# A change to a kernel

A Trainium2 kernel in raw Bass. Each change is traced through the code before it is run; then its result is given, and at the end why.

## The inputs

From the reference program:

~~~python
D_MODEL = 1024
BATCH = 1
SEQ = 256
DEPTH = 2
PLE_DIM = 256
D_FF = 2752
M_HEADS = 4
M_HEAD_DIM = 256
M_WIDTH = M_HEADS * M_HEAD_DIM
M_CHUNK = 64
CONV_K = 4
A_Q_HEADS = 16
A_KV_HEADS = 4
A_HEAD_DIM = 64
A_GROUP = A_Q_HEADS // A_KV_HEADS
A_WIDTH = A_Q_HEADS * A_HEAD_DIM
A_KV_WIDTH = A_KV_HEADS * A_HEAD_DIM
WINDOW = 128
A_BLOCK = 128
EPS = 1e-6
N_IN = 4 * M_WIDTH + 2 * M_HEADS + A_WIDTH + 2 * A_KV_WIDTH + 2 * D_MODEL
D_MIX = D_MODEL
A_DIM = D_MIX // 4
A_GROUPS = 4
A_CHUNK = 128
B_HEAD_DIM = 128
B_DIM = D_MIX // 2
B_HEADS = B_DIM // B_HEAD_DIM
B_CONV = 4
B_CHUNK = 64
C_HEAD_DIM = 64
C_DIM = D_MIX - A_DIM - B_DIM
C_HEADS = C_DIM // C_HEAD_DIM
C_CONFIGS = ((128, 1), (512, 4), (2048, 16))
C_QBLOCK = 128
ROPE_THETA = 10000.0
IN_SIZES = (A_DIM, A_DIM, 3 * B_DIM, B_DIM, B_HEADS, B_HEADS, C_DIM, C_DIM, C_DIM)
D_IN = sum(IN_SIZES)
D_FF_2 = ((8 * D_MODEL // 3 + 127) // 128) * 128
N_EXPERTS = 8
TOP_K = 2
N_DENSE = (DEPTH + 1) // 2
def setup_inputs(seed=0):
    out = dict(first_inputs(seed))
    for name, value in second_inputs(seed + 1).items():
        if name != "x":
            out[name + "_2"] = value
    return out
def setup_inputs(seed=0):
    import zlib
    import numpy as np
    out = dict(_drawn_inputs(seed))
    spreads = {}
    factors = {'ffn1_norm': 2.697,
     'm_conv_b': 8.0,
     'm_igate_b': 46.714,
     'm_out_norm': 3.387,
     'a_q_norm': 8.0,
     'a_k_norm': 6.312,
     'a_sinks': 31.293,
     'ple_norm': 4.234,
     'a_ln_g_2': 26.464,
     'a_ln_b_2': 25.271,
     'a_bs_2': 22.019,
     'b_norm_g_2': 7.558}
    for name, (base, spread) in spreads.items():
        noise = np.random.default_rng([zlib.crc32(name.encode()), seed]).standard_normal(out[name].shape)
        drawn = base * np.exp(spread * noise) if base else spread * noise
        out[name] = __import__('jax').numpy.asarray(drawn.astype(out[name].dtype))
    for name, factor in factors.items():
        out[name] = (out[name] * factor).astype(out[name].dtype)
    return out
~~~

## The kernel

This version passes the check below. Parts that the changes do not touch are left out, as marked.

~~~python
from contextlib import ExitStack, contextmanager
import numpy as np
import concourse.bass as bass
from concourse import mybir
F32 = mybir.dt.float32
F32R = mybir.dt.float32r
U32 = mybir.dt.uint32
ALU = mybir.AluOpType
ACT = mybir.ActivationFunctionType
AX = mybir.AxisListType
P = 128
T = 256
D = 1024
KT = D // P
# ... lines 15 to 24 left out
CHUNKS = 11
# ... lines 26 to 72 left out
ORDER = (0, 2, 1, 3, 4, 5)
VISITS = len(ORDER)
SLOTS = (256, 192, 128, 128, 128, 128, 64, 64)
BLOCKS = tuple(2 if SLOTS[r] > P else 1 for r in ORDER)
STEPS = VISITS * CHUNKS
HALF = P // 2
PACKED = tuple(SLOTS[r] == P + HALF for r in ORDER)
SPARE = EXPERTS
SPILLS = (1, 2, 6)
# ... lines 82 to 88 stand in the diff
            return host, k - host * CHUNKS
    return None, None
def halves(k):
    host, s = host_step(k)
    if host is None:
        return None, None, None
    n = len(LIGHT[host])
# ... lines 96 to 99 left out
def split_turn(host):
    return host is not None and len(LIGHT[host]) == 1
def light_of(host, v):
    return v // CHUNKS, v % CHUNKS
def sets_before(i):
    return i + sum(len(ranks) - (host == i) for host, ranks in LIGHT.items() if host <= i)
# ... lines 106 to 116 left out
        host, one, two = halves(k)
# ... lines 118 to 143 left out
SMALL_W = KT * GATES
# ... lines 145 to 161 left out
    one = np.zeros((P, N_CONST), np.float32)
# ... lines 163 to 211 left out
    def next(self, name, k=1):
        return self.at(name, self.add(("seen", name), k))
    def one(self, name):
        self.add(("made", name))
        return 1
# ... lines 217 to 226 left out
        for who in ("act_unit", "dve_unit"):
# ... lines 228 to 243 left out
def build(nc, stream, experts, x_t, p_t, params, rows_w, small_w, const, const2, gmlp_w, out, layers1=LAYERS, layers2=LAYERS):
# ... lines 245 to 249 left out
    with ctx:
# ... lines 251 to 259 left out
        S = {name: ctx.enter_context(nc.semaphore(name)) for name in SEMS}
# ... lines 261 to 267 left out
        swr = sb("swr", SMALL_W)
        swh = sb("swh", SMALL_W, F32R)
# ... lines 270 to 275 left out
        MIXW = 17936
        mix, mix_r = sb2("mix", MIXW)
# ... lines 278 to 287 left out
        x2v = x2[:, :].rearrange("p (s k t) -> p s k t", s=2, k=KT)
# ... lines 289 to 294 left out
        def asf(ap):
            return ap.bitcast(F32)
        def c1(name, rows=P, first=0, width=None):
            o, w = CONST[name]
            return con[0:rows, o + first:o + first + (width or w)]
# ... lines 300 to 373 left out
        slots = cut(T, at=11168)
        ring = [raw[:, r * SLAB:(r + 1) * SLAB] for r in range(RAW)] + [cut(SLAB, at=r * SLAB) for r in range(3)]
        ring_r = [raw_r[:, r * SLAB:(r + 1) * SLAB] for r in range(RAW)] + [mix_r[:, r * SLAB:(r + 1) * SLAB] for r in range(3)]
        RING = len(ring)
        def place(m):
            return m % RAW if m < n_dense else (m - n_dense) % RING
        def raw_at(m):
            return ring[place(m)]
        def lo_at(m):
            return ring_r[place(m)]
# ... lines 384 to 391 left out
        oh = mix_r[:, 10624:11136]
        oht = mix_r[:, 11648:13184]
        yh, yl = mix_r[:, 13184:15232], mix_r[:, 15232:17280]
        th, tl = gain_r[:, :].rearrange("p (b d) -> p b d", b=2), ht_r[:, :].rearrange("p (b d) -> p b d", b=2)
        perm = cut(32, at=11136)
# ... lines 397 to 410 stand in the diff
        spare_id = extra[:, 20:21]
        def weight(r, t):
            return spare_of[:, t:t + 1] if r == SPARE else perm[:, 8 * t + r:8 * t + r + 1]
        def position(r, t):
            return spare_of[:, 2 + t:3 + t] if r == SPARE else perm[:, 16 + 8 * t + r:17 + 8 * t + r]
# ... lines 416 to 480 left out
        def _(pe):
            c = Count(pe, n_dense)
            owner = {}
            def mm(out, lhs, rhs, start, stop):
                return pe.matmul(out, lhs, rhs, start=start, stop=stop, skip_group_check=True)
# ... lines 486 to 489 left out
            def unit(who, freed_by):
                k = c.get(who + "_unit")
                c.add(who + "_unit")
                if (who, k % 2) in owner:
                    name, v = owner[who, k % 2]
                    pe.wait_ge(S[name], c.at(name, v))
                owner[who, k % 2] = (freed_by, c.add(("frees", freed_by)))
                return bank_of[who][:, k % 2, :]
# ... lines 498 to 518 left out
            def project_tokens(who, freed_by, turned=None):
                bank = unit(who, freed_by)
                h, l = slab()
                for m in range(2):
                    if turned is not None:
                        if m:
                            turn_block(turned, 1)
                        pe.wait_ge(S["x2_ready"], c.next("x2_ready", 2))
# ... lines 527 to 559 left out
            def by_halves(bank, x, k, w, first, width, start, stop):
                h, l = w
                both = x[:, 0, k, P:2 * P]
                mm(bank, both, h[:, first:first + width], start, False)
                return mm(bank, both, l[:, first:first + width], False, stop)
            def turn_block(src, b):
                for dh in range(2):
# ... lines 567 to 571 left out
                    m.then_inc(S["t_full"], 1)
# ... lines 573 to 595 left out
            def ffn(src, chunks, then, at, last=WIDE):
                def gate_up(k):
                    w = [slab(), None]
                    for b in range(2):
                        bank = unit("act", "h_mul")
                        for i in range(KT):
                            if k == 0 and i % 4 == 0:
                                pe.wait_ge(S["x2_ready"], c.next("x2_ready"))
# ... lines 604 to 616 left out
                def turn(k):
# ... lines 618 to 624 left out
                    m.then_inc(S["t_full"], 1)
# ... lines 626 to 636 left out
            def moe():
# ... lines 638 to 641 left out
                def gate_up(k):
                    i = k // CHUNKS
                    w = [slab(), None]
                    for b in range(BLOCKS[i]):
# ... lines 646 to 649 left out
                        for f in range(KT):
                            if k % CHUNKS == 0 and b == 0 and f % (4 // BLOCKS[i]) == 0:
                                pe.wait_ge(S["x2_ready"], c.next("x2_ready"))
# ... lines 653 to 663 left out
                def turn(k, who):
# ... lines 665 to 673 left out
                    m.then_inc(S["t_full"], 1)
                def down(k):
# ... lines 676 to 678 left out
                    for b in range(BLOCKS[i]):
                        for dh in range(2):
                            if k % CHUNKS == 0 and i and b < BLOCKS[i - 1]:
                                pe.wait_ge(S["y_out"], c.at("y_out", taken(i - 1) + 2 * b + dh + 1))
                            for f in range(2):
                                first, last = k % CHUNKS == 0 and f == 0, k % CHUNKS == CHUNKS - 1 and f == 1
                                if b and PACKED[i]:
                                    m = by_halves(acc[:, 2 * b + dh, :], h2v[:, k % 2], f, w, f * D + dh * 512, 512, first, last)
                                else:
                                    m = by_tokens(acc[:, 2 * b + dh, :], h2v[:, k % 2], f, b, w, f * D + dh * 512, 512, first, last)
# ... lines 689 to 691 left out
                def scatter(i, t, dh, bank):
                    if t == 0 and dh == 0:
                        pe.wait_ge(S["y_out"], c.at("y_out", taken(i + 1)))
                    for b in range(BLOCKS[i]):
                        o = (i % 3) * 512 + b * T + t * P
                        f = slice(b * D + dh * 512, b * D + (dh + 1) * 512)
                        mm(bank, oht[:, o:o + P], yh[:, f], b == 0, False)
                        m = mm(bank, oht[:, o:o + P], yl[:, f], False, b == BLOCKS[i] - 1)
                    m.then_inc(S["sc_full"], 1)
                def turn_onehot(i, who):
                    pe.wait_ge(S["oh_ready"], c.next("oh_ready"))
# ... lines 703 to 710 stand in the diff
                    per = 512 // n
                    bank = unit(who, "x2_ready")
                    for j in range(per):
                        for t in range(2):
                            f = slice((g * per + j) * P, (g * per + j + 1) * P)
# ... lines 716 to 740 stand in the diff
                        for f in range(KT // 2):
                            both, o = x[:, half * KT // 2 + f, :], slice(f * 512, (f + 1) * 512)
                            mm(bank, both, h[:, o], half == 0 and f == 0, False)
                            m = mm(bank, both, l[:, o], False, half == 1 and f == KT // 2 - 1)
                        m.then_inc(S["slab_used"], 1)
                def light_turn(who):
                    pe.wait_ge(S["l_mul"], c.next("l_mul"))
                    bank = unit(who, "l_ready")
                    for f in range(2):
                        m = pe.transpose(bank[:, f * HALF:(f + 1) * HALF], hfL[:, f * P:(f + 1) * P], c1("ident", HALF, 0, HALF))
                    m.then_inc(S["t_full"], 1)
                def light_down(host, v):
# ... lines 753 to 758 left out
                    for dh in range(2):
                        for f in range(2):
                            o = slice(f * D + dh * 512, f * D + (dh + 1) * 512)
# ... lines 762 to 769 left out
                def light_middle(host, v, who):
                    if 1 <= v <= CHUNKS * len(LIGHT[host]):
                        light_turn(who)
                def light_last(host, v):
                    if v < CHUNKS * len(LIGHT[host]):
                        light_gate_up(host, v)
                def light_scatter(host, q, t, dh, bank):
                    if t == 0 and dh == 0:
                        pe.wait_ge(S["l_y_out"], c.next("l_y_out", 2))
                    _, turned, (high, low) = light_home(host, q)
                    f = slice(dh * 512, (dh + 1) * 512)
                    mm(bank, turned[:, t * P:(t + 1) * P], high[:, f], True, False)
                    mm(bank, turned[:, t * P:(t + 1) * P], low[:, f], False, True).then_inc(S["sc_full"], 1)
                def movers(k, i, at, who):
                    if i + 1 < VISITS and at == TURN:
                        turn_onehot(i + 1, who)
                    if 1 <= i < VISITS and SCATTER <= at < SCATTER + 4:
                        scatter(i - 1, (at - SCATTER) // 2, (at - SCATTER) % 2, unit(who, "sc_done"))
# ... lines 788 to 797 stand in the diff
                sums = {}
                turn_onehot(0, "dve")
                pe.wait_ge(S["th_lo"], c.next("th_lo", 2))
# ... lines 801 to 841 left out
            def layer1(l):
# ... lines 843 to 856 left out
                def scores1(g, b):
# ... lines 858 to 860 left out
                    for hh in range(4):
                        half = hh % 2
# ... lines 863 to 885 left out
                def head_turned(i, who):
# ... lines 887 to 892 left out
                    m.then_inc(S["t_full"], 1)
# ... lines 894 to 926 left out
                mm(bank, c1("blk"), sqa[:, 0:512], True, True).then_inc(S["act_full"], 1)
# ... lines 928 to 998 left out
                pe.wait_ge(S["x2_ready"], c.next("x2_ready", 4))
# ... lines 1000 to 1037 left out
            def layer2(l):
# ... lines 1039 to 1060 left out
                def turned(src, ch):
# ... lines 1062 to 1068 left out
                def turn_out(ch):
# ... lines 1070 to 1074 left out
                    m.then_inc(S["t_full"], 1)
                first = c.get("dve_unit")
                assert first % 2 == 0 and c.get("act_unit") % 2 == 0
                pe.wait_ge(S["x2_ready"], c.next("x2_ready", 4))
# ... lines 1079 to 1107 left out
                for pair in range(2):
                    broadcast(unit("act", "bc_ready"), pair, 2 * T).then_inc(S["act_full"], 1)
# ... lines 1110 to 1233 left out
            def logits(t):
                pe.wait_ge(S["x2_ready"], c.next("x2_ready", 2))
                for k in range(KT):
                    o = k * EXPERTS
                    hi, lo = (x2v[:, j, k, t * P:(t + 1) * P] for j in range(2))
# ... lines 1239 to 1261 left out
        def _(act):
            c = Count(act, n_dense)
            go = nc.scalar.activation
            def ahead(to):
                for m in c.due(to + SPLIT - 3):
                    d = m % SPLIT
                    act.wait_ge(*arrived(m))
                    if m >= SPLIT:
                        act.wait_ge(S["slab_used"], c.at("slab_used", m - SPLIT + 1))
                    go(wh[:, d * SLAB:(d + 1) * SLAB], raw_at(m), ACT.Copy).then_inc(S["hi_done"], c.one("hi_done"))
# ... lines 1272 to 1287 left out
            def load_small(j):
                act.dma_start(swr[:, :], small_w[j]).then_inc(S["sw_in"], 16)
            def split_small():
                j = c.add("small") - 1
                act.wait_ge(S["sw_in"], c.at("sw_in", 16 * (j + 1)))
                go(swh[:, 0:SMALL_W], swr[:, :], ACT.Copy).then_inc(S["sw_hi"], c.one("sw_hi"))
            def x_hi(b):
                for dh in range(2):
                    act.wait_ge(S["t_full"], c.next("t_full"))
                    go(x2v[:, 0, 4 * dh:4 * dh + 4, b * P:(b + 1) * P],
                       dveb[:, dh, :].rearrange("p (k t) -> p k t", k=4), ACT.Copy).then_inc(S["x_hi"], c.one("x_hi"))
# ... lines 1299 to 1336 left out
            def ffn(chunks, scaled, beside=None, last=WIDE, then=None):
# ... lines 1338 to 1343 left out
                for k in range(chunks + 2):
# ... lines 1345 to 1362 left out
                    if 1 <= k <= chunks:
                        act.wait_ge(S["t_full"], c.next("t_full"))
# ... lines 1365 to 1375 left out
            def moe():
                def spare(who):
                    return bank_of[who][:, (c.add(who + "_unit") - 1) % 2, :]
                def oht_copy(i, who):
                    bank = spare(who)
                    act.wait_ge(S["t_full"], c.next("t_full"))
                    n = BLOCKS[i] * T
                    go(oht[:, (i % 3) * 512:(i % 3) * 512 + n], bank[:, 0:n],
                       ACT.Copy).then_inc(S["oht_ready"], c.one("oht_ready"))
                def slots_hi(i, g, who):
                    n = BLOCKS[i] * P
                    per = 512 // n
                    x = x2v if i % 2 == 0 else mx3
# ... lines 1389 to 1401 stand in the diff
                    go(light_home(host, q)[1], bank[:, 0:T], ACT.Copy).then_inc(S["oht_ready"], c.one("oht_ready"))
                def light_lower(full):
                    bank = spare("act")
# ... lines 1405 to 1408 left out
                    go(foldL, bank[HALF:P, :], ACT.Copy).then_inc(S["half_out"], c.one("half_out"))
# ... lines 1410 to 1412 left out
                def light_hi(who):
                    bank = spare(who)
                    act.wait_ge(S["t_full"], c.next("t_full"))
                    go(hL[:, :, 0:HALF], bank[:, 0:P].rearrange("p (f t) -> p f t", f=2),
                       ACT.Copy).then_inc(S["h_hi"], c.one("h_hi"))
                def light_y_hi(host, q, full):
                    high = light_home(host, q)[2][0]
# ... lines 1420 to 1439 left out
                def light_middle(host, v, who):
                    if 1 <= v <= CHUNKS * len(LIGHT[host]):
                        light_hi(who)
                def light_last(host, v, n):
                    if v < CHUNKS * len(LIGHT[host]):
# ... lines 1445 to 1451 left out
                def movers(k, i, at, who):
                    if i + 1 < VISITS and at == TURN:
                        oht_copy(i + 1, who)
                    if 1 <= i < VISITS and SCATTER <= at < SCATTER + 4:
                        c.add(who + "_unit")
# ... lines 1457 to 1464 stand in the diff
                                c.add(who + "_unit")
                def silu(k, b, full):
                    u = c.add("act_unit") - 1
# ... lines 1468 to 1474 left out
                    if b and PACKED[k // CHUNKS]:
                        go(fold, actb[HALF:P, u % 2, :], ACT.Copy).then_inc(S["half_out"], c.one("half_out"))
                        ahead(n + 4)
                        act.wait_ge(S["half_sum"], c.next("half_sum"))
                        go(SIL[c.block][0:HALF, o:o + T], fold[:, 0:T],
# ... lines 1480 to 1497 left out
                for k in range(STEPS + 2):
# ... lines 1499 to 1509 left out
                    if k < STEPS:
                        n += 2
                    if one is not None:
# ... lines 1513 to 1519 stand in the diff
                        w = BLOCKS[(k - 1) // CHUNKS] * P - (HALF if PACKED[(k - 1) // CHUNKS] else 0)
                        act.wait_ge(S["t_full"], c.next("t_full"))
                        go(h2v[:, (k - 1) % 2, 0, :, 0:w], bank.rearrange("p (f t) -> p f t", f=2)[:, :, 0:w],
# ... lines 1523 to 1563 left out
            def layer1(l):
# ... lines 1565 to 1664 left out
                def head_hi(i, bank):
                    act.wait_ge(S["t_full"], c.next("t_full"))
# ... lines 1667 to 1834 left out
            def layer2(l):
# ... lines 1836 to 1876 left out
                def out_hi(ch):
                    act.wait_ge(S["t_full"], c.next("t_full"))
# ... lines 1879 to 1979 left out
                if l == LAYERS - 1:
                    for b in range(2):
                        go(th[:, b, :], ht3[:, b, :], ACT.Copy).then_inc(S["th_hi"], c.one("th_hi"))
# ... lines 1983 to 2008 left out
        def _(dve):
            c = Count(dve, n_dense)
            V = nc.vector
            TT, STT, TS = V.tensor_tensor, V.scalar_tensor_tensor, V.tensor_scalar
            def ahead(to):
                for m in c.due(to + SPLIT - 3):
                    d = m % SPLIT * SLAB
                    dve.wait_ge(S["hi_done"], c.at("hi_done", m + 1))
                    TT(lo_at(m), raw_at(m), asf(wh[:, d:d + SLAB]),
                       ALU.subtract).then_inc(S["lo_done"], c.one("lo_done"))
# ... lines 2019 to 2022 left out
            def first_half():
# ... lines 2024 to 2026 left out
                TT(lo_at(m)[:, 0:h], raw_at(m)[:, 0:h], asf(wh[:, d:d + h]),
                   ALU.subtract).then_inc(S["half_lo"], c.one("half_lo"))
            def second_half():
# ... lines 2030 to 2032 left out
                TT(lo_at(m)[:, h:SLAB], raw_at(m)[:, h:SLAB], asf(wh[:, d + h:d + SLAB]),
                   ALU.subtract).then_inc(S["lo_done"], c.one("lo_done"))
# ... lines 2035 to 2045 left out
            def split(dst, src, done, which=slice(None)):
                hi, lo = dst
                V.tensor_copy(hi, src).then_inc(S["dve_step"], c.one("dve_step"))
                dve.wait_ge(S["dve_step"], c.own("dve_step"))
                TT(lo, src, asf(hi), ALU.subtract).then_inc(S[done], c.one(done))
            def split_small():
                j = c.add("small") - 1
                dve.wait_ge(S["sw_hi"], c.at("sw_hi", j + 1))
                TT(swl[:, 0:SMALL_W], swr[:, :], asf(swh[:, 0:SMALL_W]), ALU.subtract).then_inc(S["sw_ready"], c.one("sw_ready"))
# ... lines 2055 to 2058 left out
            def x_lo(b):
                for dh in range(2):
                    dve.wait_ge(S["x_hi"], c.next("x_hi"))
                    k = slice(4 * dh, 4 * dh + 4)
                    o = slice(b * P, (b + 1) * P)
                    TT(x2v[:, 1, k, o], dveb[:, dh, :].rearrange("p (k t) -> p k t", k=4), asf(x2v[:, 0, k, o]),
                       ALU.subtract).then_inc(S["x2_ready"], c.one("x2_ready"))
# ... lines 2066 to 2155 left out
            def ffn(chunks, up_scale, beside=None, last=WIDE):
# ... lines 2157 to 2160 left out
                for k in range(chunks + 2):
# ... lines 2162 to 2170 left out
                    if 1 <= k <= chunks:
                        dve.wait_ge(S["h_hi"], c.next("h_hi"))
                        TT(h2v[:, (k - 1) % 2, 1], dveb[:, (k - 1) % 2, :].rearrange("p (f t) -> p f t", f=2),
                           asf(h2v[:, (k - 1) % 2, 0]), ALU.subtract).then_inc(S["h_ready"], c.one("h_ready"))
# ... lines 2175 to 2182 left out
            def moe():
                def onehot(i):
                    n = BLOCKS[i] * P
                    r = ORDER[i]
                    for t in range(2):
                        w = P + HALF if PACKED[i] else n
# ... lines 2189 to 2204 stand in the diff
                        op.then_inc(S["dve_step"], c.one("dve_step"))
                        dve.wait_ge(S["dve_step"], c.own("dve_step"))
                    key, wh_is, idf = rt[:, 0:8], rt[:, 128:192], rt[:, 16:24]
                    byrank, ranked, parts = rt[:, 24:32], rt[:, 512:576], rt[:, 576:608]
# ... lines 2209 to 2211 left out
                    step(TT(of8(ranked), of8(wh_is), key.unsqueeze(1).to_broadcast([P, 8, 8]), ALU.mult))
# ... lines 2213 to 2215 left out
                    for r in SPILLS[:2]:
                        last = TS(chosen[:, r:r + 1], byrank[:, r:r + 1], 8.0 * SLOTS[r], None, ALU.is_gt)
# ... lines 2218 to 2220 left out
                    step(TS(rest, rest, -1.0, 1.0, ALU.mult, ALU.add))
                    past = rt[:, 608:640]
                    four = lambda t: t.rearrange("p (s a) -> p s a", s=4)
                    again = lambda t, n: t.unsqueeze(1).to_broadcast([P, n, 8])
                    V.tensor_copy(past[:, 0:16], perm[:, 0:16])
                    TT(past[:, 16:32].rearrange("p (s a) -> p s a", s=2), perm[:, 16:32].rearrange("p (s a) -> p s a", s=2),
                       again(cap, 2), ALU.subtract)
                    step(TT(ranked[:, 0:8], idf, chosen, ALU.mult))
                    step(TT(four(parts), four(past), again(chosen, 4), ALU.mult))
# ... lines 2230 to 2232 left out
                def spare(who):
                    return bank_of[who][:, (c.add(who + "_unit") - 1) % 2, :]
                def slots_lo(i, g, who):
                    n = BLOCKS[i] * P
                    per = 512 // n
                    x = x2v if i % 2 == 0 else mx3
                    bank = spare(who)
                    dve.wait_ge(S["x_hi"], c.next("x_hi"))
                    b = bank.rearrange("p (k t) -> p k t", k=per)
                    hi, lo = x[:, 0, g * per:(g + 1) * per], x[:, 1, g * per:(g + 1) * per]
# ... lines 2243 to 2256 stand in the diff
                    TT(foldL, foldL, bank[0:HALF, :], ALU.add).then_inc(S["half_sum"], c.one("half_sum"))
                def light_mul():
                    dve.wait_ge(S["half_sum"], c.own("half_sum"))
                    dve.wait_ge(S["sil_ready"], c.next("sil_ready"))
                    TT(hfL, foldL[:, T:2 * T], silL, ALU.mult).then_inc(S["l_mul"], c.one("l_mul"))
                def light_lo(who):
                    bank = spare(who)
                    dve.wait_ge(S["h_hi"], c.next("h_hi"))
                    TT(hL[:, :, HALF:P], bank[:, 0:P].rearrange("p (f t) -> p f t", f=2), asf(hL[:, :, 0:HALF]),
                       ALU.subtract).then_inc(S["l_ready"], c.one("l_ready"))
                def light_y_lo(host, q):
                    high, low = light_home(host, q)[2]
                    for dh in range(2):
                        f = slice(dh * 512, (dh + 1) * 512)
                        dve.wait_ge(S["y_hi"], c.next("y_hi"))
                        TT(low[:, f], dveb[:, sums[dh], :], asf(high[:, f]), ALU.subtract).then_inc(S["l_y_out"], c.one("l_y_out"))
# ... lines 2273 to 2285 left out
                def light_middle(host, v, who):
                    if 1 <= v <= CHUNKS * len(LIGHT[host]):
                        light_lo(who)
                def light_last(host, v, n):
                    if v < CHUNKS * len(LIGHT[host]):
# ... lines 2291 to 2297 left out
                def movers(k, i, at, who):
# ... lines 2299 to 2302 left out
                    if 1 <= i < VISITS and SCATTER <= at < SCATTER + 4:
                        p = at - SCATTER
                        add_up(ORDER[i - 1], sets_before(i - 1), p // 2, p % 2, spare(who))
                    for host, ranks in LIGHT.items():
# ... lines 2307 to 2314 stand in the diff
                                nth = sets_before(host) + (1 if q == len(ranks) - 1 else -1)
                                add_up(ranks[q], nth, p // 2, p % 2, spare(who))
                def mul(k, b):
                    u = c.add("act_unit") - 1
                    o = (k % 2) * 512 + b * T
                    if b and PACKED[k // CHUNKS]:
                        dve.wait_ge(S["half_out"], c.next("half_out"))
                        TT(fold, fold, actb[0:HALF, u % 2, :], ALU.add).then_inc(S["half_sum"], c.one("half_sum"))
# ... lines 2323 to 2325 left out
                        TT(HF[c.block][0:HALF, o:o + T], fold[:, T:2 * T], SIL[c.block][0:HALF, o:o + T],
# ... lines 2327 to 2350 left out
                ahead(first + 2)
                n = first
                for k in range(STEPS + 2):
# ... lines 2354 to 2363 stand in the diff
                        mul(k, 1)
                        ahead(n + 4)
                    elif k < STEPS:
# ... lines 2367 to 2370 left out
                    if k == 0:
                        spill()
                    if one is not None:
# ... lines 2374 to 2380 stand in the diff
                        w = P if packed else BLOCKS[(k - 1) // CHUNKS] * P
                        b2 = spare(who).rearrange("p (f t) -> p f t", f=2)
                        dve.wait_ge(S["h_hi"], c.next("h_hi"))
                        hi, lo = h2v[:, (k - 1) % 2, 0], h2v[:, (k - 1) % 2, 1]
                        last = TT(lo[:, :, 0:w], b2[:, :, 0:w], asf(hi[:, :, 0:w]), ALU.subtract)
                        if packed:
                            last = TT(hi[:, :, P + HALF:T], b2[:, :, P:P + HALF], asf(hi[:, :, P:P + HALF]), ALU.subtract)
# ... lines 2388 to 2398 left out
                    if k >= 2 and (k - 2) % CHUNKS == CHUNKS - 1:
                        for b in range(BLOCKS[(k - 2) // CHUNKS]):
                            for dh in range(2):
                                f = slice(b * D + dh * 512, b * D + (dh + 1) * 512)
                                dve.wait_ge(S["y_hi"], c.next("y_hi"))
                                TT(yl[:, f], acc[:, 2 * b + dh, :], asf(yh[:, f]), ALU.subtract).then_inc(S["y_out"], c.one("y_out"))
# ... lines 2405 to 2433 left out
            def layer1(l):
# ... lines 2435 to 2530 left out
                TS(ig, b[0:4, 0:T], prm("m_igate_b", l, rows=4), None, ALU.add).then_inc(S["dve_free"], c.one("dve_free"))
# ... lines 2532 to 2591 left out
                def heads_lo(j):
                    dve.wait_ge(S["ha_hi"], c.next("ha_hi"))
                    TT(x2v[:, 1, 2 * j:2 * j + 2, :], tiles(ha, 8)[:, 2 * j:2 * j + 2, :], asf(x2v[:, 0, 2 * j:2 * j + 2, :]),
                       ALU.subtract).then_inc(S["ha_split"], c.one("ha_split"))
# ... lines 2596 to 2642 left out
            def scores_masked(i, b, mask, banks=None):
                nk = b + 1
                sc = gain[:, (i % 2) * 1024:(i % 2) * 1024 + 4 * nk * P].rearrange("p (h k) -> p h k", h=4)
                for half in range(2):
# ... lines 2647 to 2649 left out
                    STT(sc[:, half::2, :], bb, 0.125,
                               mask.unsqueeze(1).to_broadcast([P, 2, nk * P]), ALU.mult, ALU.add).then_inc(S["sc_masked"], c.one("sc_masked"))
            def scores_max(i, b, sinks):
# ... lines 2653 to 2658 left out
                if sinks is not None:
                    TT(st[:, 0:4], st[:, 0:4], sinks, ALU.max).then_inc(S["dve_step"], c.one("dve_step"))
                    dve.wait_ge(S["dve_step"], c.own("dve_step"))
                    TS(st[:, 4:8], st[:, 0:4], -1.0, None, ALU.mult).then_inc(S["dve_step"], c.one("dve_step"))
                    dve.wait_ge(S["dve_step"], c.own("dve_step"))
                    TT(st[:, 8:12], sinks, st[:, 4:8], ALU.add).then_inc(S["as_max"], c.one("as_max"))
                else:
                    TS(st[:, 4:8], st[:, 0:4], -1.0, None, ALU.mult).then_inc(S["as_max"], c.one("as_max"))
            def probs_out(i, nk, sinks, count=None):
# ... lines 2668 to 2673 left out
                else:
                    TT(sc, sc, count.unsqueeze(1).to_broadcast([P, 4, nk * P]), ALU.mult).then_inc(S["dve_step"], c.one("dve_step"))
# ... lines 2676 to 2680 left out
                TT(sc, sc, st[:, 20:24].unsqueeze(2).to_broadcast([P, 4, nk * P]), ALU.mult).then_inc(S["as_p"], c.one("as_p"))
# ... lines 2682 to 2691 left out
            def layer2(l):
# ... lines 2693 to 2698 left out
                TS(ax, b[32:36, 0:T], prm("b_dt_bias_2", l)[32:36], None, ALU.add).then_inc(S["dve_free"], c.one("dve_free"))
# ... lines 2700 to 2791 left out
                for ch in range(2):
                    TT(g4(c8(XT, ch)), bc4(c1("ident")), g4(c8(X, ch)), ALU.subtract).then_inc(S["xt_ready"], c.one("xt_ready"))
# ... lines 2794 to 2797 left out
                for level in range(1, 7):
# ... lines 2799 to 2803 left out
                    if level == 3:
                        dve.wait_ge(S["qsum_full"], c.next("qsum_full"))
                        TS(qsc, acc[:, 3, 0:8], float(P) * EPS, float(P) * EPS * EPS, ALU.mult, ALU.add).then_inc(S["qs_ready"], c.one("qs_ready"))
# ... lines 2807 to 2833 left out
                    for ch in range(2):
                        if level < 6:
                            TT(c8(X, ch), c8(X, ch), bank_in(), ALU.subtract).then_inc(S["x_new"], c.one("x_new"))
                        TT(c8(XT, ch), c8(XT, ch), bank_in(), ALU.subtract).then_inc(S["x_new"], c.one("x_new"))
# ... lines 2838 to 2866 left out
                def out_lo(ch):
                    o = slice(ch * P, (ch + 1) * P)
                    dve.wait_ge(S["oth_ready"], c.next("oth_ready"))
                    STT(x2mv[:, 1, 2:6, o], g4(dveb[:, 0, :]), prm("b_norm_g_2", l), asf(x2mv[:, 0, 2:6, o]),
                        ALU.mult, ALU.subtract).then_inc(S["yp_ready"], c.one("yp_ready"))
# ... lines 2872 to 2876 left out
                TT(VN, c8(Uc, 1), bank_in(), ALU.subtract).then_inc(S["vn_ready"], c.one("vn_ready"))
# ... lines 2878 to 2920 left out
            def route():
# ... lines 2922 to 2925 left out
                for t in range(2):
                    dve.wait_ge(S["th_hi"], c.next("th_hi"))
                    TT(tl[:, t, :], ht3[:, t, :], asf(th[:, t, :]), ALU.subtract).then_inc(S["th_lo"], c.one("th_lo"))
# ... lines 2929 to 2939 left out
                TT(comb[:, 34:36].unsqueeze(2), m[:, :, 1:2], m[:, :, 0:1], ALU.subtract).then_inc(S["top_arg"], c.one("top_arg"))
# ... lines 2941 to 2951 left out
                TS(comb[:, 36:38], comb[:, 32:34], 1.0, None, ALU.add).then_inc(S["dve_step"], c.one("dve_step"))
# ... lines 2953 to 2973 left out
                STT(key, b[:, 16:24], 8.0, c1("iota"), ALU.mult, ALU.subtract).then_inc(S["dve_step"], c.one("dve_step"))
# ... lines 2975 to 2980 left out
                TT(of8(wh_is), inner(rank), outer(c1("iota")), ALU.is_equal).then_inc(S["dve_step"], c.one("dve_step"))
                dve.wait_ge(S["dve_step"], c.own("dve_step"))
                TT(of8(among), of8(wh_is), inner(c1("iota")), ALU.mult).then_inc(S["dve_step"], c.one("dve_step"))
# ... lines 2984 to 3092 left out
~~~

## The check

Each version is built for the chip and then run in the instruction-level simulator with its race detector on. The run must end, and the outputs must be finite and agree with the reference within bounds. A version can fail by a data race, a semaphore race, a deadlock, NaN or inf, wrong values, a read of memory that it has not written, or a refusal by the build. The simulator fills memory that was never written with NaN and refuses most reads of bytes that still belong to an earlier tile.

## Change 1, to the kernel above

~~~diff
--- before.py
+++ after.py
@@ -82,7 +82,8 @@
 LIGHT = {0: (7, 6), 2: (8,)}
 SETS = VISITS + sum(len(ranks) for ranks in LIGHT.values())
 TURN, GATHER, SCATTER = 2, 5, 3
-LGATHER, LTURN, LSCATTER = {1: (0,), 2: (0, 4)}, {1: (7,), 2: (1, 7)}, {1: (18,), 2: (8, 18)}
+LTURN, LSCATTER = {1: (3 - CHUNKS,), 2: (1, 4)}, {1: (18,), 2: (8, 18)}
+assert all(len(ranks) == 2 or PACKED[host] for host, ranks in LIGHT.items())
 def host_step(k):
     for host, ranks in LIGHT.items():
         if 0 <= k - host * CHUNKS <= CHUNKS + 2:
@@ -397,14 +398,18 @@
         fold = mix[0:HALF, 17280:17792]
         hL = mix_r[:, 7168:7424].rearrange("p (f t) -> p f t", f=2)
         silL, hfL = mix[0:HALF, 7424:7680], mix[0:HALF, 7680:7936]
-        ohL = mix_r[:, 7936:8192]
+        pair = yl[:, D:D + 4 * P].rearrange("p (q t s) -> p q t s", q=2, t=2)
         foldL = cv[0:HALF, :]
         def light_home(host, q):
             spot, low = mix_r[:, 6144:7168], mix_r[:, 7168:8192]
             y = (yh[:, 0:D], yl[:, 0:D]) if q < len(LIGHT[host]) - 1 else (spot, low)
-            x = spot if q == 0 else yh[:, D:2 * D]
+            x = (spot if q == 0 else yh[:, D:2 * D]).rearrange("p (k t) -> p k t", k=KT)
+            if len(LIGHT[host]) == 1:
+                x = x2v[:, 1, :, P:2 * P]
             turned = mix_r[:, 8192:8448] if q == 0 else oht[:, 3 * T:4 * T]
-            return x.rearrange("p (k t) -> p k t", k=KT), turned, y
+            return x, turned, y
+        def twice(ap):
+            return ap.unsqueeze(1).to_broadcast([P, 2, HALF])
         extra = cut(32, at=11424)
         chosen, cap = extra[:, 0:8], extra[:, 8:16]
         spare_of = extra[:, 16:20]
@@ -703,8 +708,9 @@
                     bank = unit(who, "oht_ready")
                     for b in range(BLOCKS[i]):
                         for t in range(2):
-                            m = pe.transpose(bank[:, b * T + t * P:b * T + (t + 1) * P],
-                                             asf(oh[:, t * T + b * P:t * T + (b + 1) * P]), c1("ident"))
+                            o = t * T + b * P
+                            which = twice(asf(oh[:, o:o + HALF])) if b and PACKED[i] else asf(oh[:, o:o + P])
+                            m = pe.transpose(bank[:, b * T + t * P:b * T + (t + 1) * P], which, c1("ident"))
                     m.then_inc(S["t_full"], 1)
                 def gather(i, g, who):
                     n = BLOCKS[i] * P
@@ -716,25 +722,29 @@
                             mm(bank[:, j * n:(j + 1) * n], th[:, t, f], oh[:, t * T:t * T + n], t == 0, False)
                             m = mm(bank[:, j * n:(j + 1) * n], tl[:, t, f], oh[:, t * T:t * T + n], False, t == 1)
                     m.then_inc(S["t_full"], 1)
-                def light_gather(host, q, who):
+                def pair_gather(who):
                     pe.wait_ge(S["oh_ready"], c.next("oh_ready"))
-                    bank = unit(who, "x2_ready")
-                    for j in range(KT):
-                        for t in range(2):
-                            f, o = slice(j * P, (j + 1) * P), slice(t * P, t * P + HALF)
-                            mm(bank[:, j * HALF:(j + 1) * HALF], th[:, t, f], ohL[:, o], t == 0, False)
-                            m = mm(bank[:, j * HALF:(j + 1) * HALF], tl[:, t, f], ohL[:, o], False, t == 1)
-                    m.then_inc(S["t_full"], 1)
-                def light_onehot(who):
+                    for g in range(2):
+                        bank = unit(who, "x2_ready")
+                        for j in range(4):
+                            for t in range(2):
+                                f, both = slice((4 * g + j) * P, (4 * g + j + 1) * P), pair[:, :, t, 0:HALF]
+                                mm(bank[:, j * P:(j + 1) * P], th[:, t, f], both, t == 0, False)
+                                m = mm(bank[:, j * P:(j + 1) * P], tl[:, t, f], both, False, t == 1)
+                        m.then_inc(S["t_full"], 1)
+                def light_onehot(host, q, who):
                     bank = unit(who, "oht_ready")
                     for t in range(2):
-                        m = pe.transpose(bank[:, t * P:(t + 1) * P], asf(ohL[:, t * P:(t + 1) * P]), c1("ident"))
+                        which = asf(pair[:, q, t, :])
+                        if len(LIGHT[host]) == 1:
+                            which = twice(asf(oh[:, t * T + P + HALF:(t + 1) * T]))
+                        m = pe.transpose(bank[:, t * P:(t + 1) * P], which, c1("ident"))
                     m.then_inc(S["t_full"], 1)
                 def light_gate_up(host, v):
                     q, j = light_of(host, v)
                     x = light_home(host, q)[0]
-                    if j == 0:
-                        pe.wait_ge(S["x2_ready"], c.next("x2_ready"))
+                    if v == 0 and len(LIGHT[host]) == 2:
+                        pe.wait_ge(S["x2_ready"], c.next("x2_ready", 2))
                     bank = unit("act", "half_sum")
                     for half in range(2):
                         h, l = slab()
@@ -788,10 +798,10 @@
                     for host, ranks in LIGHT.items():
                         for q in range(len(ranks)):
                             p = k - host * CHUNKS - LSCATTER[len(ranks)][q]
-                            if k - host * CHUNKS == LGATHER[len(ranks)][q]:
-                                light_gather(host, q, who)
+                            if k == host * CHUNKS and len(ranks) == 2 and q == 0:
+                                pair_gather(who)
                             if k - host * CHUNKS == LTURN[len(ranks)][q]:
-                                light_onehot(who)
+                                light_onehot(host, q, who)
                             if 0 <= p < 4:
                                 light_scatter(host, q, p // 2, p % 2, unit(who, "sc_done"))
                 c.align()
@@ -1389,13 +1399,18 @@
                     bank = spare(who)
                     act.wait_ge(S["t_full"], c.next("t_full"))
                     w = P + HALF if PACKED[i] else n
-                    go(x[:, 0, g * per:(g + 1) * per, 0:w], bank.rearrange("p (k t) -> p k t", k=per)[:, :, 0:w],
-                       ACT.Copy).then_inc(S["x_hi"], c.one("x_hi"))
-                def light_slots_hi(host, q, who):
-                    bank = spare(who)
-                    act.wait_ge(S["t_full"], c.next("t_full"))
-                    go(light_home(host, q)[0][:, :, 0:HALF], bank.rearrange("p (k t) -> p k t", k=KT),
-                       ACT.Copy).then_inc(S["x_hi"], c.one("x_hi"))
+                    b = bank.rearrange("p (k t) -> p k t", k=per)
+                    last = go(x[:, 0, g * per:(g + 1) * per, 0:w], b[:, :, 0:w], ACT.Copy)
+                    if PACKED[i]:
+                        last = go(x[:, 1, g * per:(g + 1) * per, P:P + HALF], b[:, :, P + HALF:T], ACT.Copy)
+                    last.then_inc(S["x_hi"], c.one("x_hi"))
+                def pair_slots_hi(who):
+                    for g in range(2):
+                        b = spare(who).rearrange("p (k q t) -> p k q t", k=4, q=2)
+                        act.wait_ge(S["t_full"], c.next("t_full"))
+                        for q in range(2):
+                            last = go(light_home(0, q)[0][:, 4 * g:4 * g + 4, 0:HALF], b[:, :, q], ACT.Copy)
+                        last.then_inc(S["x_hi"], c.one("x_hi"))
                 def light_oht(host, q, who):
                     bank = spare(who)
                     act.wait_ge(S["t_full"], c.next("t_full"))
@@ -1457,8 +1472,8 @@
                     for host, ranks in LIGHT.items():
                         for q in range(len(ranks)):
                             p = k - host * CHUNKS - LSCATTER[len(ranks)][q]
-                            if k - host * CHUNKS == LGATHER[len(ranks)][q]:
-                                light_slots_hi(host, q, who)
+                            if k == host * CHUNKS and len(ranks) == 2 and q == 0:
+                                pair_slots_hi(who)
                             if k - host * CHUNKS == LTURN[len(ranks)][q]:
                                 light_oht(host, q, who)
                             if 0 <= p < 4:
@@ -1513,7 +1528,8 @@
                         ahead(n + 2)
                         n = light_first(host, one, n)
                         light_middle(host, one, who)
-                        ahead(n + 2)
+                        if one < CHUNKS * len(LIGHT[host]):
+                            ahead(n + 2)
                         n = light_last(host, one, n)
                     if 1 <= k <= STEPS:
                         bank = spare(who)
@@ -2189,16 +2205,13 @@
                         place = perm[:, 16 + 8 * t + r:17 + 8 * t + r]
                         last = TS(oh[:, t * T:t * T + w], slots[:, 0:w], place, None, ALU.is_equal)
                         if PACKED[i]:
-                            last = TS(oh[:, t * T + w:(t + 1) * T], slots[:, P:w], place, None, ALU.is_equal)
+                            last = TS(oh[:, t * T + w:(t + 1) * T], slots[:, 0:HALF], position(LIGHT[i][0], t), None, ALU.is_equal)
                     last.then_inc(S["oh_ready"], c.one("oh_ready"))
-                def light_onehot(host, q):
-                    if q:
-                        dve.wait_ge(S["oht_ready"], 2)
-                    for t in range(2):
-                        place = position(LIGHT[host][q], t)
-                        for half in range(2):
-                            o = t * P + half * HALF
-                            last = TS(ohL[:, o:o + HALF], slots[:, 0:HALF], place, None, ALU.is_equal)
+                def pair_onehot():
+                    for q in range(2):
+                        for t in range(2):
+                            last = TS(pair[:, q, t, :].rearrange("p (a s) -> p a s", a=2), twice(slots[:, 0:HALF]),
+                                      position(LIGHT[0][q], t), None, ALU.is_equal)
                     last.then_inc(S["oh_ready"], c.one("oh_ready"))
                 def spill():
                     def step(op):
@@ -2243,14 +2256,17 @@
                     w = P if PACKED[i] else n
                     last = TT(lo[:, :, 0:w], b[:, :, 0:w], asf(hi[:, :, 0:w]), ALU.subtract)
                     if PACKED[i]:
-                        last = TT(hi[:, :, P + HALF:T], b[:, :, P:P + HALF], asf(hi[:, :, P:P + HALF]), ALU.subtract)
+                        TT(hi[:, :, P + HALF:T], b[:, :, P:P + HALF], asf(hi[:, :, P:P + HALF]), ALU.subtract)
+                        last = TT(lo[:, :, P + HALF:T], b[:, :, P + HALF:T], asf(lo[:, :, P:P + HALF]), ALU.subtract)
                     last.then_inc(S["x2_ready"], c.one("x2_ready"))
-                def light_slots_lo(host, q, who):
-                    x = light_home(host, q)[0]
-                    bank = spare(who)
-                    dve.wait_ge(S["x_hi"], c.next("x_hi"))
-                    TT(x[:, :, HALF:P], bank.rearrange("p (k t) -> p k t", k=KT), asf(x[:, :, 0:HALF]),
-                       ALU.subtract).then_inc(S["x2_ready"], c.one("x2_ready"))
+                def pair_slots_lo(who):
+                    for g in range(2):
+                        b = spare(who).rearrange("p (k q t) -> p k q t", k=4, q=2)
+                        dve.wait_ge(S["x_hi"], c.next("x_hi"))
+                        for q in range(2):
+                            x = light_home(0, q)[0][:, 4 * g:4 * g + 4]
+                            last = TT(x[:, :, HALF:P], b[:, :, q], asf(x[:, :, 0:HALF]), ALU.subtract)
+                        last.then_inc(S["x2_ready"], c.one("x2_ready"))
                 def light_sum():
                     bank = spare("act")
                     dve.wait_ge(S["half_out"], c.next("half_out"))
@@ -2307,8 +2323,8 @@
                         for q in range(len(ranks)):
                             s = k - host * CHUNKS
                             p = s - LSCATTER[len(ranks)][q]
-                            if s == LGATHER[len(ranks)][q]:
-                                light_slots_lo(host, q, who)
+                            if s == 0 and len(ranks) == 2 and q == 0:
+                                pair_slots_lo(who)
                             if s == LTURN[len(ranks)][q]:
                                 c.add(who + "_unit")
                             if 0 <= p < 4:
@@ -2354,10 +2370,8 @@
                     i, at = k // CHUNKS, k % CHUNKS
                     host, one, two = halves(k)
                     who = "act" if light_banks(k) else "dve"
-                    for h, ranks in LIGHT.items():
-                        for q in range(len(ranks)):
-                            if k - h * CHUNKS == max(LGATHER[len(ranks)][q] - 1, 0):
-                                light_onehot(h, q)
+                    if k == 0:
+                        pair_onehot()
                     if k < STEPS and BLOCKS[i] == 2:
                         mul(k, 0)
                         ahead(n + 3)
@@ -2374,7 +2388,8 @@
                         ahead(n + 2)
                         n = light_first(host, one, n)
                         light_middle(host, one, who)
-                        ahead(n + 2)
+                        if one < CHUNKS * len(LIGHT[host]):
+                            ahead(n + 2)
                         n = light_last(host, one, n)
                     if 1 <= k <= STEPS:
                         packed = PACKED[(k - 1) // CHUNKS]
~~~

### Trace

1. The hunks in order.
- Constants: `LGATHER` goes. `LTURN[1]` becomes `3 - CHUNKS` = -8 and `LTURN[2]` becomes (1, 4). An assert on `PACKED[host]` is added.
- Layout: `ohL` goes. `pair` is `yl[:, D:D + 4 * P]`. The single light's x moves to `x2v[:, 1, :, P:2 * P]`. `twice` adds a step-0 broadcast.
- PE `turn_onehot`: packed block 1 transposes a `twice(...)` operand.
- PE: `pair_gather` takes two banks. `light_onehot` reads `pair` or the tail of `oh`. The `x2_ready` wait in `light_gate_up` changes.
- PE `movers`: `pair_gather` runs at k = 0.
- ACT: `slots_hi` gains a copy into `x[:, 1, ..., P:P + HALF]`. `pair_slots_hi` makes four copies. One `ahead` becomes conditional.
- DVE: the `onehot` tail uses `position(LIGHT[i][0], t)`. New are `pair_onehot`, an extra subtract in `slots_lo`, and `pair_slots_lo`. One `ahead` becomes conditional.

2. Constants. `SLOTS[r]` over `ORDER` is 256, 128, 192, 128, 128, 128, so `BLOCKS` = (2,1,2,1,1,1) and only `PACKED[2]` is true. The assert holds: host 0 has two ranks and host 2 is packed. `LIGHT[i][0]` is reached only for i = 2 and gives 8, which is `SPARE` with eight experts.

3. Where `pair` lies. `yl` is `mix_r[:, 15232:17280]`, so `pair` covers 16256 to 16768, inside block 1 of `yl`. DVE writes all of it at k = 0: q and t over (0, 1), 128 columns each. PE reads it in `pair_gather` at k = 0 and in `light_onehot` at k = 1 and k = 4. Is it overwritten under a reader? The next writer is DVE's `TT(yl[:, f], acc...)` at k = 12, behind `y_hi`. That semaphore follows a matmul of the last `down` of visit 0, which PE issues after k = 4. The Trainium skill, "TensorE: Matmul & The Clock Gate", states that matmuls start and end in program order, and that order closes the question.

4. Counts at k = 0.
- `oh_ready`: DVE made two light increments for host 0 and one for host 2, and PE waited three times. Now there is one increment in `pair_onehot` and one wait in `pair_gather`.
- `t_full`: two increments in `pair_gather`, two waits in `pair_slots_hi`.
- `x_hi`: two increments, two waits in `pair_slots_lo`.
- `x2_ready`: two increments, met by `c.next("x2_ready", 2)` at v = 0.
- Units: PE calls `unit` twice, and ACT and DVE call `spare` twice each. The two units fall in k % 2 = 0 and 1, different banks.

Host 2 now makes no light `x2_ready` increment and PE waits for none. All counts balance.

5. Reads inside a pair bank. ACT's two copies of a bank precede `x_hi`, and DVE reads that bank only after `dve.wait_ge(S["x_hi"], ...)`. The bank is freed by `x2_ready` on DVE's last subtract. The column layout matches: `both` streams (q, s), 128 columns per j, and the readers view `p (k q t)` with k = 4, q = 2, t = 64. Each group starts with `t == 0` and finishes before the next j starts, so no open group loses its bits.

6. Host 2's x. `gather` for i = 2 has n = 256 and per = 2, so bank columns 192 to 256 now carry the spare tokens. ACT writes their high part to `x[:, 1, ..., 128:192]`. DVE writes the low part to `lo[:, :, 192:256]` after `x_hi`. DVE's `lo[:, :, 0:w]` has w = 128 and does not overlap. Since 2 % 2 == 0, x is `x2v`, matching `light_home`. The packed gate-up appears to take its block from `x[:, 0, k, P:2 * P]`, as `by_halves` does. The next writer of `x2v` is visit 4, with n = 128, which leaves columns 128 to 256 of half 1 alone. The light reads at k = 23 onward follow PE's visit-2 `x2_ready` waits: with `4 // BLOCKS[i]` = 2 those are four waits covering all four groups. Their exact order against `light_gate_up` at k = 23 lies in lines left out.

7. Is `spare_of` written before its first read? `spill()` runs at k = 0. `onehot(2)` must precede `turn_onehot(2)` at k = 11 + 2 = 13, so it falls in visit 1, long after `spill`, whose `step` waits on `dve_step`. The line calling `onehot` is left out. `pair_onehot` reads `perm` for ranks 7 and 6 only.

8. Timing of host 2's turn. It fires when k - 22 = -8, so k = 14. That is after `turn_onehot(2)` waited on `oh_ready` at k = 13, and before the gather of visit 2 near k = 16. `oh` is rewritten by `onehot(3)` only after those gathers, under a wait in lines left out. The PE order from step 3 puts the k = 14 transposes before the gathers.

9. The destination `turned` for host 2, q = 0, is `mix_r[:, 8192:8448]`, shared with host 0, q = 0. Host 0 reads it in `light_scatter` at k = 8 to 11. ACT rewrites it at k = 14 behind `t_full` from a later PE transpose, so the write follows the reads. The turn for q = 1 moves from k = 7 to k = 4 and writes `oht[:, 768:1024]`. Visit 1 uses 512 to 768 only, so there is no clash.

10. `oht_ready` shifts. The order is now k = 1 (q0), 2 (visit 1), 4 (q1), 13 (visit 2), 14 (host 2), 24 (visit 3). Before the change, host 2 came after visit 3, at k = 29. The printed waits go through `unit` ownership, which counts in PE order and stays matched with ACT's `c.one`. The removed literal `dve.wait_ge(S["oht_ready"], 2)` guarded reuse of `ohL`, which no longer exists. Any wait keyed on `sets_before` in left-out lines cannot be checked.

11. Legality of `twice`. As DVE input, `twice(slots[...])` is the broadcast form that `scores_masked` uses, with dim 0 still the partition. As a transpose operand it is new: a [128, 2, 64] pattern with a step of 0, 128 elements, matching the 128-column output. The Trainium skill does not say whether TensorE accepts a step-0 operand. The printed lines show no violated limit on partitions, dtype or size. `both` is float32r, as `ohL` was, and is written by DVE `TS` into a `mix_r` view.

12. Values. The transposed block duplicates slots 128 to 192 onto both partition halves, as the old duplicated tail of `oh` did. Host 2's turn duplicates the spare one-hot, as `ohL` did.

13. The conditional `ahead`. It is skipped when `light_last` does nothing, with the same condition on ACT and DVE. `c.due` should emit the skipped slabs at the next call. That body is left out.

14. Weighing. No fault certain on every schedule was found. Semaphore and unit counts balance, and each new region has a writer before its read. The riskiest new access is ACT's k = 14 write of `turned` and the reuse of `yl` by `pair`. These are closed by `act.wait_ge(S["t_full"], ...)` and `dve.wait_ge(S["y_hi"], ...)` together with PE order. Remaining exposure is a build refusal of the step-0 transpose operand, then an earlier user of 16256 to 16768 in left-out lines. The version is expected to pass.

Verdict before the run: it passes the check (chance of passing: 57 in 100).

### Result

The version was refused by the build.

~~~text
AssertionError: matmul: the stationary operand (lhsT) lowers to [[17936, 128], [0, 2], [1, 64]], which must be a [K, M] pattern with exactly one free dimension (got 3 dims including the partition dim); slice or rearrange lhsT so its free dims merge (the compiler back end: "RHS AP can only have one free dimension")
  line 1240, in layer2: moe()
  line 836, in moe: movers(k, i, at, who)
  line 795, in movers: turn_onehot(i + 1, who)
  line 713, in turn_onehot: m = pe.transpose(bank[:, b * T + t * P:b * T + (t + 1) * P], which, c1("ident"))
~~~

## Trying a fix

The refused operand is `which` in `turn_onehot`, reached from `movers`. In `[[17936, 128], [0, 2], [1, 64]]`, 17936 is the row of `mix` (`MIXW`) and 128 the partitions; `twice` adds the step-0 pair beside the 64 columns. `pe.transpose` takes its data as the stationary operand, which may have one free dimension, and a repeat cannot merge with a run. The new `which = twice(...)` line set it off; `light_onehot` repeats the slip for host 2, hidden behind the first refusal. A repair must still put the 64 slots on both partition halves. A contiguous doubled copy would need space beside `oh`, whose tail now holds the spare tokens. Two transposes of the same 64 columns, into `bank[0:HALF]` and `bank[HALF:P]`, need no storage or semaphore.

~~~diff
--- before.py
+++ after.py
@@ -710,6 +710,10 @@
                         for t in range(2):
                             o = t * T + b * P
-                            which = twice(asf(oh[:, o:o + HALF])) if b and PACKED[i] else asf(oh[:, o:o + P])
-                            m = pe.transpose(bank[:, b * T + t * P:b * T + (t + 1) * P], which, c1("ident"))
+                            f = slice(b * T + t * P, b * T + (t + 1) * P)
+                            if b and PACKED[i]:
+                                for rows in (slice(0, HALF), slice(HALF, P)):
+                                    m = pe.transpose(bank[rows, f], asf(oh[:, o:o + HALF]), c1("ident"))
+                            else:
+                                m = pe.transpose(bank[:, f], asf(oh[:, o:o + P]), c1("ident"))
                     m.then_inc(S["t_full"], 1)
                 def gather(i, g, who):
@@ -736,8 +740,10 @@
                     bank = unit(who, "oht_ready")
                     for t in range(2):
-                        which = asf(pair[:, q, t, :])
+                        f = slice(t * P, (t + 1) * P)
                         if len(LIGHT[host]) == 1:
-                            which = twice(asf(oh[:, t * T + P + HALF:(t + 1) * T]))
-                        m = pe.transpose(bank[:, t * P:(t + 1) * P], which, c1("ident"))
+                            for rows in (slice(0, HALF), slice(HALF, P)):
+                                m = pe.transpose(bank[rows, f], asf(oh[:, t * T + P + HALF:(t + 1) * T]), c1("ident"))
+                        else:
+                            m = pe.transpose(bank[:, f], asf(pair[:, q, t, :]), c1("ident"))
                     m.then_inc(S["t_full"], 1)
                 def light_gate_up(host, v):
~~~

Every transposed operand that the patch touches now has one free dimension of 64 or 128 columns. The two outputs fill all 128 partitions of the same columns, so ACT's copies read only written words, and `t_full` still rises once, on the last transpose. The new risk is the output that starts at partition 64, a legal column tile but one that no printed transpose uses. The refusal may also have hidden a fault in the moved layouts or counts. A pass is likelier than not. Chance of passing: 72 in 100.

The patched version was refused by the build.

~~~text
DOES NOT COMPILE: (Matmult: I-16576)Source Kernel "_launch:"File "kernel.py",line 715 [INTERNAL_ERROR] [NCC_IBIR151] PSUM partition on transpose matrix multiplication outputs must be 0, got partition 64 instead!
[cut]
~~~

### A second try, on top of the first

The first cause was right and its patch fell short: the stationary refusal is gone, and the patch brought a new one. NCC_IBIR151, in a message that is cut, requires a transpose's output to start at PSUM partition 0 and got 64. That is `bank[rows, f]` with `rows` = `slice(HALF, P)`, HALF being 64; `light_onehot` does the same. A transpose can therefore give only partitions 0 to 63 of the 64 slots, and the doubling has to come later. ACT already moves partitions, as in `go(foldL, bank[HALF:P, :], ACT.Copy)`. So PE should write `bank[0:HALF, f]`, and `oht_copy` and `light_oht` should copy those rows to both halves, raising `oht_ready` only on the last copy. No storage or wait is added.

~~~diff
--- before.py
+++ after.py
@@ -712,6 +712,5 @@
                             f = slice(b * T + t * P, b * T + (t + 1) * P)
                             if b and PACKED[i]:
-                                for rows in (slice(0, HALF), slice(HALF, P)):
-                                    m = pe.transpose(bank[rows, f], asf(oh[:, o:o + HALF]), c1("ident"))
+                                m = pe.transpose(bank[0:HALF, f], asf(oh[:, o:o + HALF]), c1("ident"))
                             else:
                                 m = pe.transpose(bank[:, f], asf(oh[:, o:o + P]), c1("ident"))
@@ -742,6 +741,5 @@
                         f = slice(t * P, (t + 1) * P)
                         if len(LIGHT[host]) == 1:
-                            for rows in (slice(0, HALF), slice(HALF, P)):
-                                m = pe.transpose(bank[rows, f], asf(oh[:, t * T + P + HALF:(t + 1) * T]), c1("ident"))
+                            m = pe.transpose(bank[0:HALF, f], asf(oh[:, t * T + P + HALF:(t + 1) * T]), c1("ident"))
                         else:
                             m = pe.transpose(bank[:, f], asf(pair[:, q, t, :]), c1("ident"))
@@ -1397,6 +1395,10 @@
                     act.wait_ge(S["t_full"], c.next("t_full"))
                     n = BLOCKS[i] * T
-                    go(oht[:, (i % 3) * 512:(i % 3) * 512 + n], bank[:, 0:n],
-                       ACT.Copy).then_inc(S["oht_ready"], c.one("oht_ready"))
+                    o, whole = (i % 3) * 512, T if PACKED[i] else n
+                    last = go(oht[:, o:o + whole], bank[:, 0:whole], ACT.Copy)
+                    if PACKED[i]:
+                        for rows in (slice(0, HALF), slice(HALF, P)):
+                            last = go(oht[rows, o + T:o + n], bank[0:HALF, T:n], ACT.Copy)
+                    last.then_inc(S["oht_ready"], c.one("oht_ready"))
                 def slots_hi(i, g, who):
                     n = BLOCKS[i] * P
@@ -1421,5 +1423,11 @@
                     bank = spare(who)
                     act.wait_ge(S["t_full"], c.next("t_full"))
-                    go(light_home(host, q)[1], bank[:, 0:T], ACT.Copy).then_inc(S["oht_ready"], c.one("oht_ready"))
+                    turned = light_home(host, q)[1]
+                    if len(LIGHT[host]) == 1:
+                        for rows in (slice(0, HALF), slice(HALF, P)):
+                            last = go(turned[rows, :], bank[0:HALF, 0:T], ACT.Copy)
+                    else:
+                        last = go(turned, bank[:, 0:T], ACT.Copy)
+                    last.then_inc(S["oht_ready"], c.one("oht_ready"))
                 def light_lower(full):
                     bank = spare("act")
~~~

All transposes touched by the change now start at partition 0 and take one free dimension. ACT reads only the 64 rows that were written and fills both halves of each destination, so the scatter sees the doubled one-hot. `t_full` and `oht_ready` keep their counts, and the bank is freed after the last copy. The copy from partition 0 to 64 runs opposite to the `foldL` one. A layout or count fault hidden by the two refusals is the larger risk. Chance of passing: 77 in 100.

The patched version passed the check.

The run confirms that the patched version passes; it was not run on a chip. The patch cures the fault: the transposes are legal, ACT doubles the rows, and no wait is added. It gives up the doubling inside one transpose: `oht_copy` makes three ACT copies for the packed visit, and `light_oht` two for host 2. The two places were not tested separately. The first try's "a legal column tile" is false for a transpose: the build requires partition 0. The second try's "the doubling has to come later" is too strong: `pair_onehot` doubles host 0's one-hots before their transpose, at the cost of storage.

## Why change 1 failed

The rule that decides the case comes from the first message: the stationary operand of a matmul must be [K, M] with exactly one free dimension. Two dimensions of more than one element merge only where the outer step equals the inner step times the inner count; here the outer step is 0 and that product is 64.

Before the change, VectorE had duplicated the 64 slots in the tail of `oh`, so the transpose received a contiguous slice of 128 columns.

The second message adds a rule for the output: a transpose's PSUM output starts at partition 0.

On a chip. The build refuses this version, so no program exists and nothing reaches a chip.

The trace in hindsight. Step 11 visited the faulty operand but left out the limit that decides, the number of free dimensions: "The printed lines show no violated limit on partitions, dtype or size." It matched the operand's 128 elements to "the 128-column output", which is the wrong side: in `in.T @ identity` they become the output's partitions. It never asked which matmul side the transposed data takes, or whether the free dimensions merge.

The Trainium skill, "TensorE: Matmul & The Clock Gate", describes a transpose as `in.T @ identity` and a matmul as `lhsT.T @ rhs`, which makes `which` the stationary operand. The one-free-dimension rule itself came with the message.

Step 14 listed this refusal as "Remaining exposure" but ranked it below a pass. The patched version leaves the layouts and counts that the trace checked as they were, and it passes.

To carry over. When a change passes a broadcast or rearranged view to `pe.transpose`, or as the stationary operand of any matmul, write out its [step, count] pairs. Outside `perf_mode=DoubleRow`, the free dimensions must merge into one, which a step-0 repeat of a run of several columns cannot do. Check also that a transpose's output starts at PSUM partition 0.
